# A change to a kernel

A Trainium2 kernel in raw Bass. Each change is traced through the code before it is run; then its result is given, and at the end why.

## The inputs

From the reference program:

~~~python
D_MODEL = 1024
BATCH = 1
SEQ = 1024
DEPTH = 1
D_LRU = 1024
LRU_HEADS = 16
LRU_BW = D_LRU // LRU_HEADS
RG_C = 8.0
CONV_K = 4
D_SSD = 1024
SSD_HEAD_DIM = 64
SSD_HEADS = D_SSD // SSD_HEAD_DIM
SSD_GROUPS = 4
SSD_STATE = 128
SSD_CHUNK = 128
SSD_CONV_DIM = D_SSD + 2 * SSD_GROUPS * SSD_STATE
D_MIX = D_LRU + D_SSD
IN_COLS = 2 * D_LRU + D_SSD + SSD_CONV_DIM + SSD_HEADS
MOE_GROUPS = 4
EXPERTS_PER_GROUP = 8
N_EXPERTS = MOE_GROUPS * EXPERTS_PER_GROUP
TOP_K = 2
D_EXPERT = 512
MOE_BLOCK = 128
EPS = 1e-6
kernel_name = "hybrid_rglru_ssd_hmoe_trunk"
~~~

The reference program's inputs, by name, type and shape:

~~~text
x: float32 [1, 1024, 1024]
norm_mix: float32 [1, 1024]
w_in: float32 [1, 1024, 5136]
lru_conv_w: float32 [1, 4, 1024]
lru_conv_b: float32 [1, 1024]
lru_wa: float32 [1, 16, 64, 64]
lru_ba: float32 [1, 16, 64]
lru_wx: float32 [1, 16, 64, 64]
lru_bx: float32 [1, 16, 64]
lru_lambda: float32 [1, 1024]
lru_norm: float32 [1, 1024]
ssd_conv_w: float32 [1, 4, 2048]
ssd_conv_b: float32 [1, 2048]
ssd_dt_bias: float32 [1, 16]
ssd_a_log: float32 [1, 16]
ssd_d: float32 [1, 16]
ssd_norm: float32 [1, 1024]
w_out: float32 [1, 2048, 1024]
norm_ffn: float32 [1, 1024]
w_coarse: float32 [1, 1024, 4]
b_coarse: float32 [1, 4]
w_fine: float32 [1, 4, 1024, 8]
b_fine: float32 [1, 4, 8]
w_gate: float32 [1, 32, 1024, 512]
w_up: float32 [1, 32, 1024, 512]
w_down: float32 [1, 32, 512, 1024]
final_norm: float32 [1024]
~~~

## The kernel

This version passes the check below. Parts that the changes do not touch are left out, as marked.

~~~python
from contextlib import ExitStack
import numpy as np
import concourse.bass as bass
from concourse import mybir
F32 = mybir.dt.float32
F32R = mybir.dt.float32r
I32 = mybir.dt.int32
ALU = mybir.AluOpType
ACT = mybir.ActivationFunctionType
AX_X = mybir.AxisListType.X
P = 128
D = 1024
SEQ = 1024
KT = D // P
TT = SEQ // P
NH = 16
HD = 64
NG = 4
CONV_K = 4
MG, EG = 4, 8
NE = MG * EG
DE = 512
EPS = 1e-6
DT_COL = 5 * D
GR = KT * P // 2
RAW, SPL = 5, 2
B_AT = 4
B_PER = 10
N_GR = B_AT + 8 * B_PER - 2
NR = MG + NE
MAX_OVER = 15
NBLK = NE + MAX_OVER + 1
CH = KT + DE // P
KD = DE // P
HL = 6
# ... lines 36 to 40 left out
PV = {}
# ... lines 42 to 44 left out
class Steps:
    def __init__(self, eng, sem):
        self.eng, self.sem, self.done, self.turn = eng, sem, 0, None
    def link(self, ins):
        ins.then_inc(self.sem, 1)
        self.done += 1
        self.eng.wait_ge(self.sem, self.done if self.turn is None else self.turn + self.done)
# ... lines 52 to 56 left out
def link(eng, ins, sem, value):
    ins.then_inc(sem, 1)
    eng.wait_ge(sem, value)
def wait(eng, sem, value):
    if not (isinstance(value, int) and value <= 0):
        eng.wait_ge(sem, value)
def turns(eng, first, count, body, st=None, per=0):
# ... lines 64 to 71 left out
def build(nc, a):
    with ExitStack() as ctx:
        def sb(name, shape, dt=F32):
            return ctx.enter_context(nc.sbuf_tensor(name, shape, dt))
        def sem(name):
            return ctx.enter_context(nc.semaphore(name))
# ... lines 78 to 81 left out
        h2_d, y_d = dram("h2_d", [SEQ, D]), dram("y_d", [2 * SEQ, D])
        ps = ctx.enter_context(nc.psum_tensor("ps", [P, 8, 512], F32))
        def pair(b):
            return ps[:, b:b + 2, :].rearrange("p b n -> p (b n)")
        pv = sb("pv", [P, NPV])
        ident = sb("ident", [P, P])
        ones = sb("ones", [P, P])
        prep = sb("prep", [P, 4, 8])
        eps = sb("eps", [P, 2])
        stat = sb("stat", [P, 8, 16])
# ... lines 92 to 100 left out
        mixer = ExitStack()
        def hold(stack, name, shape, dt=F32):
            return stack.enter_context(nc.sbuf_tensor(name, shape, dt))
        XBC = hold(mixer, "XBC", [P, 16, SEQ])
        HR = hold(mixer, "HR", [P, KT, SEQ])
        def area_of(tile):
            def area(at, *dims):
                n = int(np.prod(dims))
                assert at + n <= tile.shape[1], (at, dims)
                t = tile[:, at:at + n]
                if len(dims) == 2:
                    return t.rearrange("p (a b) -> p a b", b=dims[1])
                if len(dims) == 3:
                    return t.rearrange("p (a b c) -> p a b c", b=dims[1], c=dims[2])
                return t
# ... lines 116 to 122 left out
        area = area_of(tmp)
        TR, AA, TI, A2, G = (area(1024 * k, D) for k in range(5))
        raw = area(5120, RAW, GR)
        colv = area(7680, 3, TT, NH)
        decb = area(8064, TT, NH)
        wblk = area(8192, 2, P)
        xall = XBC[:, 6:14, :]
        xn = [HR[:, k, :] for k in range(2)]
        HF = [HR[:, 2 + k, :].rearrange("p (k n) -> p k n", n=P) for k in range(2)]
        junk = HR[:, 4, :]
        NS = TT * NH
        sv = {n: HR[:, 5, 136 * k:136 * (k + 1)] for k, n in
              enumerate(["v", "nab", "e", "s", "s2", "p", "out"])}
        hrow = junk[:, 0:2 * NH].rearrange("p (a b) -> p a b", b=NH)
# ... lines 137 to 162 stand in the diff
        ring_gu = sb("ring_gu", [P, KT, D])
        XB, YB, SGH = sb("XB", [P, D]), sb("YB", [P, D]), sb("SGH", [P, 2 * DE])
        SG, HID = SGH[:, 0:DE], SGH[:, DE:2 * DE]
        XTH, XTL = sb("XTH", [P, D], F32R), sb("XTL", [P, D], F32R)
        HTH, HTL = sb("HTH", [P, DE], F32R), sb("HTL", [P, DE], F32R)
        split_a = sb("split_a", [P, 2, D], F32R)
        late = sb("late", [P, 8, D])
        split_c = sb("split_c", [P, 6, D], F32R)
        stay = sb("stay", [P, 8448 + 2 * SPL * GR - 6 * D])
        ring = [ring_gu[:, j, :] if j < KT else ring_dn[:, j - KT, :] for j in range(CH)]
# ... lines 173 to 181 stand in the diff
        par_done, ones_ready, hrow_in = map(sem, ("par_done", "ones_ready", "hrow_in"))
        dev_ready, inv_ready, xn_ready, xt_ready, hf_ready, xh_ready, xl_ready = map(
            sem, ("dev_ready", "inv_ready", "xn_ready", "xt_ready", "hf_ready", "xh_ready",
                  "xl_ready"))
        vr_ready, vt_mm, acs_mm, row_mm, sp_arg, sp_exp, dt_ready, scr_out = map(
            sem, ("vr_ready", "vt_mm", "acs_mm", "row_mm", "sp_arg", "sp_exp", "dt_ready",
                  "scr_out"))
        g_in = [sem(f"g_in{k}") for k in range(RAW)]
        g_hi, g_lo, g_used = map(sem, ("g_hi", "g_lo", "g_used"))
        wblk_in, gt_mm, z_out = map(sem, ("wblk_in", "gt_mm", "z_out"))
        tap_u, tap_e, tap_o, u_ready, cv_e, cv_o = map(
            sem, ("tap_u", "tap_e", "tap_o", "u_ready", "cv_e", "cv_o"))
        gate_act, a2_act, m2_ready, sq_act, lru_done, silu_e, silu_o, g_act, lru_g, z_act = map(
            sem, ("gate_act", "a2_act", "m2_ready", "sq_act", "lru_done", "silu_e", "silu_o",
                  "g_act", "lru_g", "z_act"))
        xc_in, ea_in = sem("xc_in"), sem("ea_in")
        l_in = [sem("l_in0"), sem("l_in1")]
        zc_in = [sem("zc_in0"), sem("zc_in1")]
        ts_mm, st_mm, yo_mm, y_mm = map(sem, ("ts_mm", "st_mm", "yo_mm", "y_mm"))
        xw_ready, sm_ready, diff_ready, min_ready, e_ready, m_ready, st_upd, yt_done, comb = map(
            sem, ("xw_ready", "sm_ready", "diff_ready", "min_ready", "e_ready", "m_ready",
# ... lines 203 to 212 stand in the diff
        rt = late[:, :, :].rearrange("p a n -> p (a n)")
        at = [0]
        def route_tile(*dims):
            n = int(np.prod(dims))
            t = rt[:, at[0]:at[0] + n]
            at[0] += n
# ... lines 219 to 236 left out
        rt_arg, rt_exp, rk_in, rk_mm, ab_in, tab_mm, tab_ready = map(
            sem, ("rt_arg", "rt_exp", "rk_in", "rk_mm", "ab_in", "tab_mm", "tab_ready"))
        wch_in = [sem(f"wch_in{j}") for j in range(CH)]
        hi_made, lo_made, ch_used, xb_in, xb_mm, xt_hi, xt_lo, sg_act, hid_ready = map(
            sem, ("hi_made", "lo_made", "ch_used", "xb_in", "xb_mm", "xt_hi", "xt_lo", "sg_act",
                  "hid_ready"))
        hidt_mm, ht_hi, ht_lo, yb_act, y_out = map(
            sem, ("hidt_mm", "ht_hi", "ht_lo", "yb_act", "y_out"))
        YL = [late[:, 2 * p:2 * p + 2, :] for p in range(2)]
        FSQ = late[:, 6, :]
        yl_in = [sem("yl_in0"), sem("yl_in1")]
        x3_ready, dev3, o_ready, out_done = map(sem, ("x3_ready", "dev3", "o_ready", "out_done"))
# ... lines 249 to 252 left out
        def _(sp):
            for t in range(TT):
                sp.dma_start(xall[:, t, :], a["x"][t]).then_inc(x_in[t], 16)
# ... lines 256 to 268 left out
            with sp.Fori(1, 8) as i:
                for g in range(B_PER):
                    sp.wait_ge(g_lo, i * B_PER + (g + 1 - B_PER))
# ... lines 272 to 274 left out
                        blocks(i)
            for at in range(RAW + 7 * B_PER, N_GR):
                sp.wait_ge(g_lo, at + 1 - RAW)
# ... lines 278 to 294 stand in the diff
                        "(j q) s -> q j s", q=2)[q][:, bass.ds(c * P, P)
                        ].partition_broadcast(HD)).then_inc(ea_in, 16)
                wait(sp, comb, c - 1)
                sp.dma_start(ZC[p], z_d.rearrange("(j p) n -> p j n", p=P)[
                    :, :, bass.ds(c * P, P)]).then_inc(zc_in[p], 16)
            def two_chunks(i):
# ... lines 301 to 338 stand in the diff
                    load(j, e)
                for j in range(KT, CH):
                    sp.wait_ge(lo_made, e * CH + (DN_AT - 2 * CH + j + 1))
                    load(j, e - 1)
            for j in range(KT, CH):
                sp.wait_ge(lo_made, (NE - 1) * CH + DN_AT - CH + j + 1)
                sp.dma_start(ring[j], a["moe"][(NE - 1) * CH + j]).then_inc(wch_in[j], 16)
            sp.wait_ge(tab_ready, 1)
            n_over = sp.value_load(over_i[0:1, 15:16], min_val=0, max_val=MAX_OVER)
            with sp.Fori(0, MAX_OVER) as o:
                with sp.If(n_over > o):
                    e = sp.value_load(over_i[0:1, bass.ds(o, 1)], min_val=0, max_val=NE - 1)
                    for j in range(CH):
                        sp.wait_ge(lo_made, o * CH + (OVER_AT - CH + 1 + j))
# ... lines 353 to 361 left out
        def _(pe):
            def project(at, slot, bank):
                for q in range(2):
                    pe.wait_ge(g_lo, at + (q + 1))
                    w = (slot + q) % SPL
                    for k in range(KT // 2):
                        col = slice(k * P, (k + 1) * P)
                        kk = q * (KT // 2) + k
                        for n, (wp, x) in enumerate(((GH, XH), (GH, XL), (GL, XH))):
                            for h in range(2):
                                mm = pe.matmul(ps[:, bank + h, :], wp[:, w, col],
# ... lines 373 to 375 left out
                    mm.then_inc(g_used, 1)
            pe.wait_ge(const_in, 48)
            for t in range(TT):
# ... lines 379 to 381 left out
                for k in range(KT):
                    mm = pe.transpose(ps[:, 2 * (t % 2) + k // 4, (k % 4) * P:(k % 4 + 1) * P],
                                      xn[t % 2][:, k * P:(k + 1) * P], ident[:, :])
                mm.then_inc(xt_ready, 1)
# ... lines 386 to 388 left out
            for c in range(TT):
                mm = pe.transpose(ps[:, 4, c * NH:(c + 1) * NH], VR[:, c * P:(c + 1) * P],
                                  ident[0:NH, 0:NH])
            mm.then_inc(vt_mm, 1)
# ... lines 393 to 398 left out
            for c in range(TT):
                mm = pe.transpose(ps[0:NH, 6 + c // 4, (c % 4) * P:(c % 4 + 1) * P],
                                  colv[:, 0, c, :], ident[:, :])
            mm.then_inc(row_mm, 1)
            pe.wait_ge(sp_exp, 3)
            def turn(i):
                at = i * B_PER + B_AT
                wait(pe, gate_act, i * 2)
                project(at, 0, 4)
                wait(pe, g_act, i)
# ... lines 409 to 413 left out
                for g in range(2):
                    for h in range(2):
                        mm = pe.matmul(ps[:, 6 - 2 * g + h, :], wblk[:, g, :],
                                       HR[:, bass.ds(i, 1), h * 512:(h + 1) * 512].rearrange(
                                           "p a n -> p (a n)"), start=True, stop=True)
                    mm.then_inc(gt_mm, 1)
                pe.wait_ge(z_act, i + 1)
                project(at + 4, 0, 2)
                pe.wait_ge(cv_e, i + 1)
                project(at + 6, 0, 0)
                if not (isinstance(i, int) and i == 7):
                    pe.wait_ge(cv_o, i + 1)
# ... lines 426 to 433 stand in the diff
                for k in range(KT):
                    pe.transpose(ps[:, 2 + k // 4, (k % 4) * P:(k % 4 + 1) * P],
                                 XC[:, k, :], ident[:, :])
                for g in range(NG):
                    pe.transpose(ps[:, 4, g * P:(g + 1) * P], XC[:, KT + g, :], ident[:, :])
                for g in range(NG):
                    mm = pe.matmul(ps[:, 5, g * P:(g + 1) * P], XC[:, KT + g, :],
                                   XBC[:, 12 + g, bass.ds(c * P, P)], start=True, stop=True)
                mm.then_inc(ts_mm, 1)
                pe.wait_ge(xw_ready, c + 1)
                pe.wait_ge(bt_ready, c + 1)
                wait(pe, st_upd, c)
                for g in range(NG):
                    mm = pe.matmul(ps[:, 6 + g // 2, (g % 2) * 256:(g % 2 + 1) * 256],
                                   BT[:, g, :], XW[:, g * 256:(g + 1) * 256],
                                   start=True, stop=True)
                mm.then_inc(st_mm, 1)
                pe.wait_ge(sm_ready, c + 1)
                for j in range(KT):
                    mm = pe.matmul(ps[:, 4 + j // 4, (j % 4) * P:(j % 4 + 1) * P],
# ... lines 454 to 456 left out
                mm.then_inc(yo_mm, 1)
                pe.wait_ge(m_ready, c + 1)
                for h in range(NH):
                    j, q = h // 2, h % 2
                    mm = pe.matmul(ps[HD * q:HD * (q + 1), 2 + j // 4,
# ... lines 462 to 464 left out
                mm.then_inc(y_mm, 1)
            LP = [None]
            def two_chunks(i):
                for p in range(2):
                    LP[0] = L[p]
                    chunk(i * 2 + p)
# ... lines 471 to 495 stand in the diff
                    pe.wait_ge(ht2_act, t)
                for k in range(KT):
                    mm = pe.transpose(ps[:, 4 + k // 4, (k % 4) * P:(k % 4 + 1) * P],
                                      H2[t % 2][:, k * P:(k + 1) * P], ident[:, :])
                mm.then_inc(ht2_mm, 1)
            def route(t):
                pe.wait_ge(ht2_act, t + 1)
                if t >= 1:
                    pe.wait_ge(lg_done, t)
                for k in range(KT):
# ... lines 506 to 526 stand in the diff
            flat = lambda t: t.rearrange("p a b -> p (a b)")
            pe.matmul(ps[:, 7, 0:TT * NE], above, flat(r_sum), start=True, stop=False)
            pe.matmul(ps[:, 7, 0:TT * NE], ones[:, :], flat(r_pre), start=False, stop=True)
            pe.matmul(ps[:, 7, TT * NE:TT * NE + NE], ones[:, :], r_tot, start=True,
                      stop=True).then_inc(rk_mm, 1)
            pe.wait_ge(ab_in, 1)
            for n in range(2 * TT):
                mm = pe.matmul(ps[:, 7, 0:2 * NBLK], r_A[:, n, :],
                               r_B[:, n, :, :].rearrange("p a b -> p (a b)"),
                               start=(n == 0), stop=(n == 2 * TT - 1))
            mm.then_inc(tab_mm, 1)
            def turn_rows(count):
                pe.wait_ge(xb_in, count * 16)
                for k in range(KT):
                    mm = pe.transpose(ps[:, 2 + k // 4, (k % 4) * P:(k % 4 + 1) * P],
                                      XB[:, k * P:(k + 1) * P], ident[:, :])
                mm.then_inc(xb_mm, 1)
            def split_product(bank, hi, lo, k, at, slot, last):
                pe.wait_ge(lo_made, at + 1)
                rows = slice(k * P, (k + 1) * P)
                for n, (x, w) in enumerate(((hi, WH), (hi, WL), (lo, WH))):
                    for h in range(2):
                        mm = pe.matmul(ps[:, bank + h, :], x[:, rows],
                                       w[slot % HL][:, h * 512:(h + 1) * 512],
                                       start=(k == 0 and n == 0), stop=(last and n == 2))
                mm.then_inc(ch_used, 1)
# ... lines 553 to 562 left out
            def turn_hidden(b):
                pe.wait_ge(hid_ready, b + 1)
                for k in range(KD):
                    mm = pe.transpose(ps[:, 4, k * P:(k + 1) * P], HID[:, k * P:(k + 1) * P],
                                      ident[:, :])
                mm.then_inc(hidt_mm, 1)
# ... lines 569 to 586 left out
        def _(act):
            st = Steps(act, act_step)
            act.wait_ge(par_done, 1)
            for t in range(TT):
                act.wait_ge(x_in[t], 16)
# ... lines 592 to 600 left out
            for t in range(TT):
                if t >= 2:
                    act.wait_ge(xt_ready, t - 1)
                act.activation(xn[t % 2], xall[:, t, :], ACT.Copy,
                               scale=stat[:, 2, t:t + 1]).then_inc(xn_ready, 1)
# ... lines 606 to 609 left out
            act.wait_ge(g_used, 2)
# ... lines 611 to 621 left out
            act.activation(EA, pair(6)[0:NH, :], ACT.Exp).then_inc(sp_exp, 1)
# ... lines 623 to 625 left out
            def z_tile(i):
                link(act, act.activation(A2, pair(2), ACT.Silu), z_act, i + 1)
                act.dma_start(z_d.rearrange("(j p) n -> j p n", p=P)[bass.ds(i, 1)].rearrange(
                    "a p n -> p (a n)"), A2).then_inc(z_out, 16)
            act.wait_ge(g_used, 4)
# ... lines 631 to 633 left out
            def turn(i):
# ... lines 635 to 638 left out
                act.wait_ge(g_used, used + 2)
                link(act, act.activation(HR[:, bass.ds(i, 1), :].rearrange("p a n -> p (a n)"), pair(4), ACT.Identity, bias=param("lru_cb", i),
                                         scale=param("lru_cw", i, 24)), tap_u, i + 1)
                act.wait_ge(g_used, used + 4)
# ... lines 643 to 659 left out
                act.wait_ge(z_out, i * 16 + 16)
# ... lines 661 to 663 left out
                act.wait_ge(g_used, used + 6)
                link(act, act.activation(xbc(1), pair(2), ACT.Identity,
# ... lines 666 to 668 left out
                link(act, act.activation(two(1), two(1), ACT.Silu), silu_o, i + 1)
                act.wait_ge(g_used, used + 8)
                wait(act, lru_g, i)
                link(act, act.activation(G, pair(0), ACT.Gelu_apprx_tanh), g_act, i + 1)
                if not (isinstance(i, int) and i == 7):
                    act.wait_ge(g_used, used + 10)
                    z_tile(i + 1)
# ... lines 676 to 682 stand in the diff
            def chunk(c, p, last=False):
                act.wait_ge(ts_mm, c + 1)
                wait(act, st_mm, c)
                link(act, act.activation(BT.rearrange("p g n -> p (g n)"), ps[:, 4, :],
                                         ACT.Copy), bt_ready, c + 1)
                wait(act, accl, c)
                y = HR[:, bass.ds(c, 1), :].rearrange("p a n -> p (a n)")
# ... lines 690 to 695 stand in the diff
                                         XBC[:, 0:KT, bass.ds(c * P, P)], ACT.Square),
                     sqs, c + 1)
                if not last:
                    decay_exp(c + 1, 1 - p)
# ... lines 700 to 702 left out
            with act.Fori(1, 3) as i:
                chunk(i * 2, 0)
                chunk(i * 2 + 1, 1)
# ... lines 706 to 718 stand in the diff
                act.wait_ge(ht2_mm, t + 1)
                if t >= 1:
                    act.wait_ge(lg_mm, t)
                link(act, act.activation(H2T.rearrange("p k n -> p (k n)"), pair(4), ACT.Copy),
# ... lines 723 to 725 left out
            def to_hi(j, b, at, slot):
                act.wait_ge(wch_in[j], b * 16 + 16)
                if not (isinstance(at, int) and at < HL):
                    act.wait_ge(ch_used, at + (1 - HL))
                act.activation(WH[slot % HL], ring[j], ACT.Copy).then_inc(hi_made, 1)
            def gates(b, used):
                act.wait_ge(ch_used, used)
                if not (isinstance(b, int) and b == 0):
                    act.wait_ge(hid_ready, b)
                act.activation(SG, ps[:, 0, :], ACT.Silu).then_inc(sg_act, 1)
            def rows_hi(b):
                act.wait_ge(xb_mm, b + 1)
                act.activation(XTH[:, :], pair(2), ACT.Copy).then_inc(xt_hi, 1)
            def hidden_hi(b):
                act.wait_ge(hidt_mm, b + 1)
                act.activation(HTH[:, :], ps[:, 4, :], ACT.Copy).then_inc(ht_hi, 1)
            def rows_out(b, used):
# ... lines 743 to 750 stand in the diff
            for j in range(KT // 2):
                to_hi(j, 1, CH + GU_AT + j, GU_AT + j)
            hidden_hi(0)
            def turn(b, last):
                for j in range(KT // 2, KT):
                    to_hi(j, b, b * CH + (GU_AT + j), GU_AT + j)
                for j in range(KT, CH):
                    to_hi(j, b - 1, b * CH + (DN_AT - CH + j), DN_AT - CH + j)
                gates(b, b * CH + (GU_AT + KT))
                rows_hi(b + 1)
                if not last:
# ... lines 762 to 782 left out
            for t in range(TT):
# ... lines 784 to 786 left out
                if t % 4 == 3:
                    half = slice(t - 3, t + 1)
                    link(act, act.activation(stat[:, 5, half], stat[:, 4, half], ACT.Sqrt,
                                             bias=eps[:, 0:1], scale=1.0 / D), dev3, t // 4 + 1)
            for t in range(TT):
                act.wait_ge(o_ready, t + 1)
                act.dma_start(a["out"][t], X2[:, t, :]).then_inc(out_done, 16)
        @block.vector
        def _(dve):
# ... lines 796 to 802 left out
            def lower(t):
                dve.wait_ge(xh_ready, t + 1)
                cols = slice(t * P, (t + 1) * P)
                dve.tensor_tensor(XL[:, :, cols], HF[t % 2], XH[:, :, cols].bitcast(F32),
                                  ALU.subtract).then_inc(xl_ready, 1)
            for t in range(TT):
# ... lines 809 to 811 left out
                for j in range(2):
                    dve.tensor_tensor(
# ... lines 814 to 816 left out
                        .to_broadcast([P, 4, P]), ALU.mult).then_inc(hf_ready, 1)
# ... lines 818 to 831 left out
            cols = lambda name: pv[:, PV[name]:PV[name] + 8]
# ... lines 833 to 861 left out
            def taps(acc, bank, name, i, stride, last_sem, count, col=0):
                for back in (1, 2, 3):
                    w = param(name, i, stride * (3 - back) + col)
                    ins = dve.scalar_tensor_tensor(
# ... lines 866 to 869 left out
                    else:
                        link(dve, ins, last_sem, count)
            def turn(i):
                part = lambda t, j: lambda n: t[:, bass.ds(j, 1), n:].rearrange(
# ... lines 874 to 889 left out
                dve.wait_ge(g_act, i + 1)
                link(dve, dve.tensor_tensor(hr(0), hr(0), G, ALU.mult), lru_g, i + 1)
            turns(dve, 0, 8, turn, st, 8)
            dve.wait_ge(g_used, N_GR)
# ... lines 894 to 898 left out
            def chunk(c, p, turn, last=False):
                col = lambda q: colv[:, q, bass.ds(c, 1), :].rearrange(
                    "p a h -> p (a h)").unsqueeze(2).to_broadcast([P, NH, HD])
                dve.wait_ge(ts_mm, c + 1)
                wait(dve, y_mm, c)
# ... lines 904 to 919 left out
                dve.wait_ge(y_mm, c + 1)
# ... lines 921 to 935 left out
                dve.tensor_reduce(ACCS[:, bass.ds(c * P, P)],
                                  SQ.rearrange("p (k n) -> p n k", n=P), AX_X, ALU.add
                                  ).then_inc(accs, 1)
# ... lines 939 to 947 left out
            chunk(7, 1, 3, last=True)
            def logits(t):
                dve.wait_ge(lg_mm, t + 1)
                link(dve, dve.tensor_tensor(LG[:, t, :], ps[:, 6, 0:NR], nrow[:, 2 * D:],
# ... lines 952 to 967 stand in the diff
                    dve.wait_ge(h2_out[t % 2], 16 * (t // 2))
                    dve.wait_ge(ht2_mm, t - 1)
# ... lines 970 to 977 stand in the diff
                st.link(dve.tensor_reduce(mx, vals, AX_X, ALU.max))
                st.link(dve.tensor_tensor(eq, vals, b3(mx, w), ALU.is_equal))
                st.link(dve.tensor_tensor(pos, eq, falling[:, 0:w].unsqueeze(1)
                                          .to_broadcast([P, TT, w]), ALU.mult))
                st.link(dve.tensor_reduce(r_pm, pos, AX_X, ALU.max))
                st.link(dve.tensor_tensor(out, pos, b3(r_pm, w), ALU.is_equal))
            coarse, fine = LG[:, :, 0:MG], LG[:, :, MG:NR].rearrange("p t (g e) -> p t g e", e=EG)
            first_max(coarse, MG, r_cmax, r_eq, r_pos, r_oh)
            st.link(dve.tensor_tensor(r_exp[:, 0:TT * MG].rearrange("p (t g) -> p t g", g=MG),
                                      coarse, b3(r_cmax, MG), ALU.subtract))
            st.link(dve.tensor_tensor(r_fo, fine, r_oh.unsqueeze(3).to_broadcast(
# ... lines 989 to 1043 left out
            for k in range(2):
                half = r_B[:, k * TT:(k + 1) * TT, 1, :]
                ins = dve.tensor_tensor(half, half, b3(tokid, NBLK), ALU.mult)
# ... lines 1047 to 1064 left out
            def normed_rows(half):
                at = slice(4 * half, 4 * half + 4)
                dve.wait_ge(dev3, half + 1)
# ... lines 1068 to 1072 left out
            def to_lo(j, at, slot):
                dve.wait_ge(hi_made, at + 1)
                dve.tensor_tensor(WL[slot % HL], ring[j], WH[slot % HL].bitcast(F32),
                                  ALU.subtract).then_inc(lo_made, 1)
# ... lines 1077 to 1079 left out
            def rows_lo(b):
                dve.wait_ge(xt_hi, b + 1)
                dve.tensor_tensor(XTL[:, :], pair(2), XTH[:, :].bitcast(F32),
                                  ALU.subtract).then_inc(xt_lo, 1)
            def hidden_lo(b):
                dve.wait_ge(ht_hi, b + 1)
# ... lines 1086 to 1092 stand in the diff
            for j in range(KT // 2):
                to_lo(j, CH + GU_AT + j, GU_AT + j)
            hidden_lo(0)
            def turn(b, last):
# ... lines 1097 to 1102 left out
                if not last:
# ... lines 1104 to 1121 left out
            for t in range(TT):
                dve.wait_ge(yl_in[t % 2], 16 * (t // 2 + 1))
                for k in range(2):
                    ins = dve.scalar_tensor_tensor(X2[:, t, :], YL[t % 2][:, k, :],
# ... lines 1126 to 1129 left out
                    else:
                        ins.then_inc(x3_ready, 1)
# ... lines 1132 to 1135 left out
        def _(pool):
            st = Steps(pool, pool_step)
            def split(at, slot, loads):
                r, w = slot % RAW, slot % SPL
                pool.wait_ge(g_in[r], loads * 16)
                wait(pool, g_used, at + (1 - SPL))
                link(pool, pool.tensor_tensor(GH[:, w, :], raw[:, r, :],
                                        ones[:, 0:1].to_broadcast([P, GR]), ALU.mult),
                     g_hi, at + 1)
                pool.tensor_tensor(GL[:, w, :], raw[:, r, :], GH[:, w, :].bitcast(F32),
                                   ALU.subtract).then_inc(g_lo, 1)
            pool.wait_ge(ones_ready, 1)
            for at in range(B_AT):
                split(at, at, at // RAW + 1)
            def turn(i, count=B_PER):
                for g in range(count):
                    split(i * B_PER + (B_AT + g), B_AT + g,
                          i * (B_PER // RAW) + ((B_AT + g) // RAW + 1))
# ... lines 1154 to 1162 stand in the diff
                pool.wait_ge(l_in[p], turn * 16 + 16)
                link(pool, pool.tensor_tensor(
                    L[p], L[p], colv[:, 0, bass.ds(c, 1), :].rearrange("p a h -> p (a h)")
                    .unsqueeze(2).to_broadcast([P, NH, P]), ALU.subtract), diff_ready, c + 1)
            chunk_y = lambda c: XBC[:, 0:KT, bass.ds(c * P, P)]
            def chunk(c, p, turn, last=False):
                pool.wait_ge(xc_in, c * 16 + 16)
                y = chunk_y(c)
                link(pool, pool.tensor_tensor(y, y, wide("ssd_d"), ALU.mult), xd_ready, c + 1)
                if not last:
# ... lines 1173 to 1183 stand in the diff
                chunk(i * 2, 0, i)
# ... lines 1185 to 1194 stand in the diff
                    pool.wait_ge(xb_mm, b)
                st.link(pool.tensor_copy(idx_g[:, :], tab_i[:, 1, bass.ds(b, 1)]))
                pool.tensor_tensor(pad[:, 0:1], one, one, ALU.mult)
                pool.indirect_dma_start(
                    out=XB[:, :], out_offset=None, in_=h2_d,
                    in_offset=bass.IndirectOffsetOnAxis(ap=idx_g[:, 0:1], axis=0),
                    bounds_check=SEQ - 1, oob_is_err=False).then_inc(xb_in, 16)
            def scatter(b):
                pool.wait_ge(yb_act, b + 1)
                pool.wait_ge(y_out, b * 16)
                st.link(pool.tensor_copy(idx_s[:, :], tab_i[:, 0, bass.ds(b, 1)]))
# ... lines 1206 to 1227 left out
def kernel(**inputs):
# ... lines 1229 to 1232 left out
    w_in = f["w_in"][0]
# ... lines 1234 to 1240 left out
    win = tiles[order[:-1]].reshape(N_GR, P, GR)
    wblk = np.zeros((KT, P, 2, P), np.float32)
    for g, name in enumerate(("lru_wa", "lru_wx")):
        for q in range(2):
            s = slice(HD * q, HD * (q + 1))
            wblk[:, s, g, s] = f[name][0].reshape(KT, 2, HD, HD)[:, q]
    pv = np.concatenate([
        rows(f["norm_mix"][0]), rows(f["lru_conv_w"][0]), rows(f["lru_conv_b"][0]),
        rows(f["lru_ba"][0].reshape(-1)), rows(f["lru_bx"][0].reshape(-1)),
        rows(f["lru_lambda"][0]), rows(f["lru_norm"][0]), rows(f["ssd_norm"][0]),
# ... lines 1251 to 1257 stand in the diff
                           f["b_fine"][0].reshape(-1)])
    gu = np.stack([f["w_gate"][0].reshape(NE, KT, P, DE), f["w_up"][0].reshape(NE, KT, P, DE)],
                  axis=3).reshape(NE, KT, P, 2 * DE)
    moe = np.concatenate([gu, f["w_down"][0].reshape(NE, DE // P, P, D)], axis=1)
# ... lines 1262 to 1281 left out
~~~

## The check

Each version is built for the chip and then run in the instruction-level simulator with its race detector on. The run must end, and the outputs must be finite and agree with the reference within bounds. A version can fail by a data race, a semaphore race, a deadlock, NaN or inf, wrong values, a read of memory that it has not written, or a refusal by the build. The simulator fills memory that was never written with NaN and refuses most reads of bytes that still belong to an earlier tile.

## Change 1, to the kernel above

~~~diff
--- before.py
+++ after.py
@@ -137,26 +137,37 @@
         VR, ACS, EA = HR[0:NH, 6, :], HR[0:NH, 7, :], XBC[0:NH, 15, :]
         first.close()
         second = ExitStack()
-        c_hi = hold(second, "c_hi", [P, 16384])
+        c_hi = hold(second, "c_hi", [P, 8 * D])
+        YLH = hold(second, "YLH", [P, KT, SEQ], F32R)
         c_lo = hold(second, "c_lo", [P, 8448 + 2 * SPL * GR])
         area = area_of(c_hi)
         XDT, XW, SQL = area(0, D), area(1024, D), area(2048, D)
         BT, SM = area(3072, NG, P), area(3584, NG, P)
         EAB, STATE, YT, SQ = area(4096, KT, P), area(5120, D), area(6144, D), area(7168, D)
-        WO_S, WO_L = area(0, KT, D), area(8192, KT, D)
         area = area_of(c_lo)
         ZC = [area(1024 * k, KT, P) for k in range(2)]
         L = [area(2048, NH, P), area(8448, NH, P)]
         ACCL, ACCS = area(4096, D), area(5120, D)
         XC = area(6144, 12, P)
-        XR = [area(0, D), area(1024, D)]
-        H2 = [area(2048, D), area(3072, D)]
+        XR = [area(at, 512) for at in (0, 512, 1024, 1536, 4096, 4608, 5120, 5632)]
+        H2 = [area(0, D), area(1024, D)]
         H2T = area(4096, KT, P)
+        JUNK = area(5120, D)
+        wraw = area(6144, 3, 512)
         second.close()
+        mixer.close()
+        third = ExitStack()
+        YSL = hold(third, "YSL", [P, KT, SEQ], F32R)
+        hold(third, "over_x2", [P, KT, SEQ])
+        YLL = hold(third, "YLL", [P, KT, SEQ], F32R)
+        YSH = hold(third, "YSH", [P, KT, SEQ], F32R)
+        LW = hold(third, "LW", [P, 2, KT, 512], F32R)
+        hold(third, "over_h2", [P, 2048])
+        SW = hold(third, "SW", [P, 2, 2, 512], F32R)
+        third.close()
         iota, rowid1 = cst[:, 0:P], cst[:, P:P + 16]
         tokid, falling = cst[:, P + 16:P + 24], cst[:, P + 24:P + 32]
         above = cst[:, P + 32:2 * P + 32]
-        mixer.close()
         ring_dn = sb("ring_dn", [P, KD, D])
         split_b = sb("split_b", [P, 4, D], F32R)
         X2 = sb("X2", [P, TT, D])
@@ -173,9 +184,9 @@
         parts = [t[:, n, :] for t, m in ((split_a, 2), (split_b, 4), (split_c, 6))
                  for n in range(m)]
         WH, WL = parts[0::2], parts[1::2]
-        wr = stay[:, 0:KT * NR].rearrange("p (k n) -> p k n", n=NR)
-        LG = stay[:, 288:288 + TT * NR].rearrange("p (t n) -> p t n", n=NR)
-        nrow = stay[:, 576:576 + 2 * D + NR]
+        wr = stay[:, 1536:1536 + KT * NR].rearrange("p (k n) -> p k n", n=NR)
+        LG = stay[:, 1824:1824 + TT * NR].rearrange("p (t n) -> p t n", n=NR)
+        nrow = stay[:, 2112:2112 + 2 * D + NR]
         const_in, late_in = sem("const_in"), sem("late_in")
         x_in = [sem(f"x_in{t}") for t in range(TT)]
         act_step, dve_step, pool_step = sem("act_step"), sem("dve_step"), sem("pool_step")
@@ -203,10 +214,12 @@
                   "st_upd", "yt_done", "comb"))
         bt_ready, sql, accl, xd_ready, lru_w, sqs, accs, ssd_w = map(
             sem, ("bt_ready", "sql", "accl", "xd_ready", "lru_w", "sqs", "accs", "ssd_w"))
-        wo_in = [sem("wo_in0"), sem("wo_in1")]
-        xr_in = [sem("xr_in0"), sem("xr_in1")]
-        ss_mm, devo, invo = sem("ss_mm"), sem("devo"), sem("invo")
-        wol_mm, wos_mm, x2_l, x2_s = map(sem, ("wol_mm", "wos_mm", "x2_l", "x2_s"))
+        ylh_act, yll_done, ysh_act, ysl_done = map(
+            sem, ("ylh_act", "yll_done", "ysh_act", "ysl_done"))
+        w_in3 = [sem(f"w_in{k}") for k in range(3)]
+        w_hi, w_lo, w_used, pass_mm, last_mm, evac, x2_done = map(
+            sem, ("w_hi", "w_lo", "w_used", "pass_mm", "last_mm", "evac", "x2_done"))
+        ss_mm, devo = sem("ss_mm"), sem("devo")
         dev2, inv2, h2_ready = sem("dev2"), sem("inv2"), sem("h2_ready")
         h2_out = [sem("h2_out0"), sem("h2_out1")]
         ht2_mm, ht2_act, lg_mm, lg_done = map(sem, ("ht2_mm", "ht2_act", "lg_mm", "lg_done"))
@@ -278,17 +291,23 @@
                 granule(at, at)
             sp.dma_start(cst[:, :], a["cst"]).then_inc(late_in, 16)
             sp.wait_ge(scr_out, 32)
+            sp.wait_ge(g_lo, N_GR)
             sp.wait_ge(silu_e, 8)
-            sp.wait_ge(silu_o, 8)
+            sp.wait_ge(silu_o, 7)
             sp.wait_ge(z_out, 16 * 8)
-            sp.wait_ge(lru_g, 8)
-            sp.wait_ge(g_used, N_GR)
             def chunk_loads(c, p):
                 wait(sp, ts_mm, c)
                 sp.dma_start(XC, XBC[:, 0:12, bass.ds(c * P, P)]).then_inc(xc_in, 16)
+                if isinstance(c, int) and c == 0:
+                    sp.wait_ge(lru_done, 8)
+                elif isinstance(c, int) and c == 1:
+                    sp.wait_ge(g_used, N_GR)
                 wait(sp, y_mm, c - 1)
                 sp.dma_start(L[p], acs_d[:, bass.ds(c * P, P)].partition_broadcast(P)
                              ).then_inc(l_in[p], 16)
+                if isinstance(c, int) and c == 0:
+                    sp.wait_ge(g_used, N_GR)
+                    sp.wait_ge(lru_g, 8)
                 wait(sp, yt_done, c)
                 for q in range(2):
                     sp.dma_start(EAB[HD * q:HD * (q + 1)], ea_d.rearrange(
@@ -301,38 +320,46 @@
                 for p in range(2):
                     chunk_loads(i * 2 + p, p)
             two_chunks(0)
-            sp.dma_start(WO_L, a["wout"][:, 0:8, :]).then_inc(wo_in[0], 16)
             with sp.Fori(1, 4) as i:
                 two_chunks(i)
+            def w_granule(n):
+                sp.dma_start(wraw[:, n % 3, :], a["wout"][n]).then_inc(w_in3[n % 3], 16)
+            def x_half(m):
+                sp.dma_start(XR[m % 8], a["x"][m % 8][:, m // 8 * 512:(m // 8 + 1) * 512]
+                             ).then_inc(x_in[m % 8], 16)
+            sp.wait_ge(ts_mm, 8)
+            for n in range(3):
+                w_granule(n)
             sp.wait_ge(comb, 8)
-            sp.wait_ge(accs, 8)
-            sp.wait_ge(accl, 8)
-            sp.dma_start(WO_S, a["wout"][:, 8:16, :]).then_inc(wo_in[1], 16)
+            for m in range(4):
+                x_half(m)
             sp.dma_start(wr, a["wr"]).then_inc(late_in, 16)
             sp.dma_start(nrow, a["nrow"].partition_broadcast(P)).then_inc(late_in, 16)
+            sp.wait_ge(ss_mm, 1)
+            for m in range(4, 8):
+                x_half(m)
+            for n in range(3, 4 * KT):
+                sp.wait_ge(w_lo, n - 2)
+                w_granule(n)
+                if 8 <= n - 3 < 16:
+                    sp.wait_ge(evac, n - 10)
+                    x_half(n - 3)
+                if n == 26:
+                    sp.wait_ge(pass_mm, 16)
+                    for j in range(KT):
+                        sp.dma_start(ring[j], a["moe"][j]).then_inc(wch_in[j], 16)
             for t in range(TT):
-                if t >= 2:
-                    sp.wait_ge(x2_l, t - 1)
-                sp.dma_start(XR[t % 2], a["x"][t]).then_inc(xr_in[t % 2], 16)
-                if t >= 1:
-                    sp.wait_ge(h2_ready, t)
-                    sp.dma_start(h2_d[P * (t - 1):P * t, :], H2[(t - 1) % 2]).then_inc(
-                        h2_out[(t - 1) % 2], 16)
-            sp.wait_ge(h2_ready, TT)
-            sp.dma_start(h2_d[P * (TT - 1):, :], H2[(TT - 1) % 2]).then_inc(
-                h2_out[(TT - 1) % 2], 16)
-            sp.wait_ge(wol_mm, TT)
-            sp.wait_ge(wos_mm, TT)
+                sp.wait_ge(h2_ready, t + 1)
+                sp.dma_start(h2_d[P * t:P * (t + 1), :], H2[t % 2]).then_inc(h2_out[t % 2], 16)
+            sp.wait_ge(last_mm, TT)
+            for j in range(KT, CH):
+                sp.dma_start(ring[j], a["moe"][j]).then_inc(wch_in[j], 16)
             def load(j, e):
                 sp.dma_start(ring[j], a["moe"][bass.ds(e * CH + j, 1)].rearrange(
                     "a p n -> p (a n)")).then_inc(wch_in[j], 16)
             for j in range(KT):
-                sp.dma_start(ring[j], a["moe"][j]).then_inc(wch_in[j], 16)
-            for j in range(KT):
                 sp.wait_ge(lo_made, j + 1)
                 sp.dma_start(ring[j], a["moe"][CH + j]).then_inc(wch_in[j], 16)
-            for j in range(KT, CH):
-                sp.dma_start(ring[j], a["moe"][j]).then_inc(wch_in[j], 16)
             with sp.Fori(2, NE) as e:
                 for j in range(KT):
                     sp.wait_ge(lo_made, e * CH + (GU_AT - CH + j + 1))
@@ -426,8 +453,8 @@
                     project(at + 8, 0, 2)
             turns(pe, 0, 8, turn)
             pe.wait_ge(cv_o, 8)
-            pe.wait_ge(g_act, 8)
             pe.wait_ge(gate_act, 16)
+            pe.wait_ge(silu_o, 8)
             def chunk(c):
                 pe.wait_ge(xc_in, c * 16 + 16)
                 wait(pe, yt_done, c)
@@ -471,25 +498,54 @@
             two_chunks(0)
             with pe.Fori(1, 4) as i:
                 two_chunks(i)
+            pe.wait_ge(yll_done, 8)
+            pe.wait_ge(g_act, 8)
+            pe.wait_ge(yt_done, 8)
+            pe.wait_ge(st_upd, 8)
+            def product(n, t, bank, parts, w):
+                cols = slice(t * P, (t + 1) * P)
+                k = n % KT
+                for m, (y, wp) in enumerate(((parts[0], w[0]), (parts[0], w[1]),
+                                             (parts[1], w[0]))):
+                    mm = pe.matmul(ps[:, bank, :], y[:, k, cols], wp,
+                                   start=(k == 0 and m == 0), stop=(k == KT - 1 and m == 2))
+                return mm
+            split_w = lambda n: [SW[:, n % 2, q, :] for q in range(2)]
+            for k in range(2):
+                pe.wait_ge(w_lo, k + 1)
+                for t in range(TT - 1):
+                    product(k, t, t, (YLH, YLL), split_w(k))
             pe.wait_ge(accl, 8)
             pe.wait_ge(accs, 8)
-            for r, acc in enumerate((ACCL, ACCS)):
+            for q, acc in enumerate((ACCL, ACCS)):
                 for t in range(TT):
-                    mm = pe.matmul(ps[:, 6, r * TT + t:r * TT + t + 1],
+                    mm = pe.matmul(ps[:, 7, q * TT + t:q * TT + t + 1],
                                    acc[:, t * P:(t + 1) * P], ones[:, 0:1],
                                    start=True, stop=True)
             mm.then_inc(ss_mm, 1)
-            pe.wait_ge(lru_w, 8)
-            pe.wait_ge(ssd_w, 8)
             pe.wait_ge(devo, 1)
-            pe.wait_ge(late_in, 48)
-            def out_half(t, bank, y, w, signal):
-                for h in range(2):
-                    for k in range(KT):
-                        mm = pe.matmul(ps[:, bank + h, :], y[:, k, t * P:(t + 1) * P],
-                                       w[:, k, h * 512:(h + 1) * 512], start=(k == 0),
-                                       stop=(k == KT - 1))
-                mm.then_inc(signal, 1)
+            for k in range(2):
+                product(k, TT - 1, TT - 1, (YLH, YLL), split_w(k)).then_inc(w_used, 1)
+            for n in range(2, 3 * KT):
+                pe.wait_ge(w_lo, n + 1)
+                if n >= 2 * KT:
+                    pe.wait_ge(ysl_done, n % KT + 1)
+                for t in range(TT):
+                    if n % KT == 0:
+                        pe.wait_ge(evac, n - KT + t + 1)
+                    mm = product(n, t, t, (YLH, YLL) if n < 2 * KT else (YSH, YSL), split_w(n))
+                    if n % KT == KT - 1:
+                        mm.then_inc(pass_mm, 1)
+                if n % KT < KT - 1:
+                    mm.then_inc(w_used, 1)
+            def last_half(t, half):
+                for k in range(half * KT // 2, (half + 1) * KT // 2):
+                    if t == 0:
+                        pe.wait_ge(w_lo, 3 * KT + k + 1)
+                    mm = product(3 * KT + k, t, t % 2, (YSH, YSL),
+                                 [LW[:, q, k, :] for q in range(2)])
+                if half == 1:
+                    mm.then_inc(last_mm, 1)
             def turn_h2(t):
                 pe.wait_ge(h2_ready, t + 1)
                 if t >= 1:
@@ -506,21 +562,19 @@
                     mm = pe.matmul(ps[:, 6, 0:NR], H2T[:, k, :], wr[:, k, :],
                                    start=(k == 0), stop=(k == KT - 1))
                 mm.then_inc(lg_mm, 1)
-            pe.wait_ge(wo_in[0], 16)
-            for t in range(TT):
-                if t >= 1:
-                    pe.wait_ge(x2_l, t)
-                out_half(t, 0, HR, WO_L, wol_mm)
+            pe.wait_ge(evac, 3 * TT)
+            pe.wait_ge(late_in, 48)
+            for t in range(TT + 1):
+                if t < TT:
+                    if t >= 2:
+                        pe.wait_ge(x2_done, t - 1)
+                    last_half(t, 0)
+                if t >= 2:
+                    route(t - 2)
+                if t < TT:
+                    last_half(t, 1)
                 if t >= 1:
                     turn_h2(t - 1)
-                if t == 0:
-                    pe.wait_ge(wo_in[1], 16)
-                else:
-                    pe.wait_ge(x2_s, t)
-                out_half(t, 2, XBC, WO_S, wos_mm)
-                if t >= 1:
-                    route(t - 1)
-            turn_h2(TT - 1)
             route(TT - 1)
             pe.wait_ge(lg_done, TT)
             pe.wait_ge(rk_in, 1)
@@ -676,7 +730,6 @@
             turns(act, 0, 8, turn, st, 2)
             act.wait_ge(g_used, N_GR)
             act.wait_ge(lru_g, 8)
-            act.wait_ge(z_out, 16 * 8)
             def decay_exp(c, p):
                 act.wait_ge(min_ready, c + 1)
                 link(act, act.activation(L[p], L[p], ACT.Exp), e_ready, c + 1)
@@ -690,6 +743,8 @@
                 link(act, act.activation(SQL, y, ACT.Square), sql, c + 1)
                 link(act, act.activation(y, y, ACT.Copy, scale=param("lru_norm", c)),
                      lru_w, c + 1)
+                act.activation(YLH[:, bass.ds(c, 1), :].rearrange("p a n -> p (a n)"), y,
+                               ACT.Copy).then_inc(ylh_act, 1)
                 act.wait_ge(comb, c + 1)
                 wait(act, accs, c)
                 link(act, act.activation(SQ.rearrange("p (k n) -> p k n", n=P),
@@ -706,13 +761,17 @@
             chunk(6, 0)
             chunk(7, 1, last=True)
             act.wait_ge(ss_mm, 1)
-            link(act, act.activation(stat[:, 3, :], ps[:, 6, 0:2 * TT], ACT.Sqrt,
+            link(act, act.activation(stat[:, 3, :], ps[:, 7, 0:2 * TT], ACT.Sqrt,
                                      bias=eps[:, 0:1], scale=1.0 / D), devo, 1)
+            act.wait_ge(ssd_w, 8)
+            act.wait_ge(comb, 8)
+            for k in range(KT):
+                act.activation(YSH[:, k, :], XBC[:, k, :], ACT.Copy).then_inc(ysh_act, 1)
             for t in range(TT):
-                act.wait_ge(x2_s, t + 1)
+                act.wait_ge(x2_done, t + 1)
                 if t >= 1:
                     act.wait_ge(h2_ready, t)
-                st.link(act.activation(ACCS, X2[:, t, :], ACT.Square,
+                st.link(act.activation(JUNK, X2[:, t, :], ACT.Square,
                                        accum_out=stat[:, 0, t:t + 1]))
                 link(act, act.activation(stat[:, 1, t:t + 1], stat[:, 0, t:t + 1], ACT.Sqrt,
                                          bias=eps[:, 0:1], scale=1.0 / D), dev2, t + 1)
@@ -743,8 +802,11 @@
                 act.wait_ge(ch_used, used)
                 act.wait_ge(y_out, b * 16)
                 act.activation(YB[:, :], pair(5), ACT.Copy).then_inc(yb_act, 1)
+            act.wait_ge(lg_mm, TT)
+            for j in range(HL):
+                to_hi(j, 0, j, j)
             rows_hi(0)
-            for j in range(KT):
+            for j in range(HL, KT):
                 to_hi(j, 0, j, j)
             gates(0, KT)
             rows_hi(1)
@@ -952,16 +1014,30 @@
                                             ALU.add), lg_done, t + 1)
             dve.wait_ge(late_in, 48)
             dve.wait_ge(devo, 1)
-            link(dve, dve.reciprocal(stat[:, 4, :], stat[:, 3, :]), invo, 1)
+            st.link(dve.reciprocal(stat[:, 4, :], stat[:, 3, :]))
+            for k in range(KT):
+                dve.wait_ge(ysh_act, k + 1)
+                dve.tensor_tensor(YSL[:, k, :], XBC[:, k, :], YSH[:, k, :].bitcast(F32),
+                                  ALU.subtract).then_inc(ysl_done, 1)
+            for m in range(3 * TT):
+                t, cols = m % TT, slice(0, 512) if m // TT != 1 else slice(512, D)
+                x2 = X2[:, t, cols]
+                dve.wait_ge(pass_mm, m + 1)
+                if m < 2 * TT:
+                    dve.wait_ge(x_in[t], 16 * (m // TT + 2))
+                    ins = dve.scalar_tensor_tensor(x2, ps[:, t, :], stat[:, 4, t:t + 1], XR[t],
+                                                   ALU.mult, ALU.add)
+                else:
+                    dve.wait_ge(evac, m)
+                    ins = dve.scalar_tensor_tensor(
+                        x2, ps[:, t, :], stat[:, 4, TT + t:TT + t + 1], x2, ALU.mult, ALU.add)
+                ins.then_inc(evac, 1)
             for t in range(TT):
-                dve.wait_ge(wol_mm, t + 1)
-                dve.wait_ge(xr_in[t % 2], 16 * (t // 2 + 1))
-                link(dve, dve.scalar_tensor_tensor(X2[:, t, :], pair(0), stat[:, 4, t:t + 1],
-                                                   XR[t % 2], ALU.mult, ALU.add), x2_l, t + 1)
-                dve.wait_ge(wos_mm, t + 1)
-                link(dve, dve.scalar_tensor_tensor(X2[:, t, :], pair(2),
+                x2 = X2[:, t, 512:D]
+                dve.wait_ge(last_mm, t + 1)
+                link(dve, dve.scalar_tensor_tensor(x2, ps[:, t % 2, :],
                                                    stat[:, 4, TT + t:TT + t + 1],
-                                                   X2[:, t, :], ALU.mult, ALU.add), x2_s, t + 1)
+                                                   x2, ALU.mult, ALU.add), x2_done, t + 1)
                 dve.wait_ge(dev2, t + 1)
                 st.link(dve.reciprocal(stat[:, 2, t:t + 1], stat[:, 1, t:t + 1]))
                 if t >= 2:
@@ -970,8 +1046,9 @@
                 link(dve, dve.scalar_tensor_tensor(H2[t % 2], X2[:, t, :], stat[:, 2, t:t + 1],
                                                    nrow[:, 0:D], ALU.mult, ALU.mult),
                      h2_ready, t + 1)
-                if t >= 1:
-                    logits(t - 1)
+                if t >= 2:
+                    logits(t - 2)
+            logits(TT - 2)
             logits(TT - 1)
             b3 = lambda t, w: t.unsqueeze(2).to_broadcast([P, TT, w])
             def first_max(vals, w, mx, eq, pos, out):
@@ -1086,7 +1163,8 @@
                 dve.tensor_tensor(HTL[:, :], ps[:, 4, :], HTH[:, :].bitcast(F32),
                                   ALU.subtract).then_inc(ht_lo, 1)
             rows_lo(0)
-            for j in range(KT):
+            dve.wait_ge(lo_made, HL)
+            for j in range(HL, KT):
                 to_lo(j, j, j)
             hidden(0)
             rows_lo(1)
@@ -1154,9 +1232,6 @@
             with pool.Fori(0, 7) as i:
                 turn(i)
             turn(7, B_PER - 2)
-            pool.wait_ge(g_used, N_GR)
-            pool.wait_ge(lru_g, 8)
-            st.link(pool.memset(ACCL, 0.0))
             wide = lambda name: pv[:, PV[name]:PV[name] + KT].unsqueeze(2).to_broadcast(
                 [P, KT, P])
             def decays(c, p, turn):
@@ -1173,11 +1248,38 @@
                     decays(c + 1, 1 - p, turn + p)
                 pool.wait_ge(sql, c + 1)
                 link(pool, pool.tensor_tensor(ACCL, ACCL, SQL, ALU.add), accl, c + 1)
+                pool.wait_ge(ylh_act, c + 1)
+                part = lambda t: t[:, bass.ds(c, 1), :].rearrange("p a n -> p (a n)")
+                pool.tensor_tensor(part(YLL), part(HR), part(YLH).bitcast(F32),
+                                   ALU.subtract).then_inc(yll_done, 1)
+                if last:
+                    split_w(0)
+                    split_w(1)
                 pool.wait_ge(sqs, c + 1)
                 pool.tensor_tensor(pad[:, 0:1], ones[:, 0:1], ones[:, 0:1], ALU.mult)
                 y = chunk_y(c)
                 pool.tensor_tensor(y, y, wide("ssd_norm"), ALU.mult).then_inc(ssd_w, 1)
+            def split_w(n):
+                k, q, last = n % KT, n // KT, n >= 3 * KT
+                hi, lo = ((LW[:, q2, k, :] if last else SW[:, n % 2, q2, :]) for q2 in range(2))
+                pool.wait_ge(w_in3[n % 3], 16 * (n // 3 + 1))
+                if n < 2:
+                    pool.wait_ge(y_mm, 7)
+                elif not last:
+                    if (n - 2) % KT == KT - 1:
+                        pool.wait_ge(pass_mm, n - 1)
+                    else:
+                        pool.wait_ge(w_used, (n - 2) // KT * (KT - 1) + (n - 2) % KT + 1)
+                else:
+                    pool.wait_ge(pass_mm, 2 * TT)
+                raw_w = wraw[:, n % 3, :]
+                link(pool, pool.tensor_tensor(hi, raw_w, ones[:, 0:1].to_broadcast([P, 512]),
+                                              ALU.mult), w_hi, n + 1)
+                pool.tensor_tensor(lo, raw_w, hi.bitcast(F32), ALU.subtract).then_inc(w_lo, 1)
             decays(0, 0, 0)
+            pool.wait_ge(g_used, N_GR)
+            pool.wait_ge(lru_g, 8)
+            st.link(pool.memset(ACCL, 0.0))
             chunk(0, 0, 0)
             chunk(1, 1, 0)
             with pool.Fori(1, 3) as i:
@@ -1185,10 +1287,16 @@
                 chunk(i * 2 + 1, 1, i)
             chunk(6, 0, 3)
             chunk(7, 1, 3, last=True)
+            for n in range(2, 4 * KT):
+                split_w(n)
+            pool.wait_ge(last_mm, TT)
+            for j in range(HL):
+                pool.wait_ge(hi_made, j + 1)
+                pool.tensor_tensor(WL[j], ring[j], WH[j].bitcast(F32), ALU.subtract
+                                   ).then_inc(lo_made, 1)
             pool.wait_ge(tab_ready, 1)
             pool.wait_ge(h2_out[0], 16 * TT // 2)
             pool.wait_ge(h2_out[1], 16 * TT // 2)
-            pool.wait_ge(wos_mm, TT)
             one = ones[:, 0:1]
             def gather(b):
                 if not (isinstance(b, int) and b == 0):
@@ -1251,7 +1359,7 @@
         rows(f["ssd_conv_w"][0]), rows(f["ssd_conv_b"][0]),
         rows(np.repeat(f["ssd_d"][0], HD))], axis=1)
     hpar = np.stack([f["ssd_dt_bias"][0], f["ssd_a_log"][0]])
-    wout = f["w_out"][0].reshape(2 * KT, P, D).transpose(1, 0, 2)
+    wout = f["w_out"][0].reshape(2, KT, P, 2, 512).transpose(0, 3, 1, 2, 4).reshape(-1, P, 512)
     fine = f["w_fine"][0].transpose(1, 0, 2).reshape(D, NE)
     wr = np.concatenate([f["w_coarse"][0], fine], axis=1).reshape(KT, P, NR).transpose(1, 0, 2)
     nrow = np.concatenate([f["norm_ffn"][0], f["final_norm"], f["b_coarse"][0],
~~~

### Trace

1. Hunks in order.
- Tiles: `c_hi` shrinks to 8D and `YLH` is added. `third` overlays YSL, YLL, YSH, LW, SW. XR, H2, H2T, JUNK and wraw move within `c_lo`.
- `stay`: wr, LG and nrow shift by 1536.
- Semaphores: ylh_act to x2_done are added; the wo/xr/wol/wos/x2_l/x2_s family is removed.
- SP: the waits before chunk 0 change. There are 32 weight granules, 16 x halves, early ring loads, and h2 stores in a loop.
- PE: three passes run over eight banks. The last pass alternates banks 0/1, interleaved with turn_h2 and route.
- ACT: YLH and YSH copies, JUNK, and six early `to_hi` calls.
- DVE: YSL, 24 evacuations, and the last half.
- Pool: YLL, `split_w`, and six early low parts.
- Host: `wout` is reordered.

2. Addresses, in words from the mixer base. XBC is 0..16383, HR ..24575, c_hi ..32767, YLH ..40959, and c_lo 40960..51455. In `third`, YSL is 0, over_x2 8192, YLL 16384, YSH 24576, LW 32768, over_h2 40960 and SW 43008..45055. The later `sb` tiles are ring_dn 0, split_b 4096, X2 8192, ring_gu 16384, XB through split_a 24576..32767, late 32768, split_c 40960..47103 and stay 47104. So YLL lies on HR, YSL on XBC[0:8], LW on YLH, SW on L[0], and split_c on c_lo 0..6143. nrow ends at 2112+2084=4196, inside stay's 4352. wraw takes stay 0..1535, and wr starts at 1536.

3. Does the early chunk start overwrite live data? XC covers raw slots 2..4, and `sp.wait_ge(g_lo, N_GR)` closes that. L[0] covers TI and A2; its load follows `lru_done` 8 and z_out 128. The instruction behind lru_done is left out. L[1] covers GH/GL and EAB covers XH; both follow g_used N_GR. ZC and ACCL follow lru_g 8. PE now waits silu_o 8 before reading XBC 12..15. Chunks do not use banks 0/1, and `pe.wait_ge(g_act, 8)` precedes the passes.

4. In-place splits. Pool reads HR[c] and YLH[c] after ylh_act c+1, which follows the linked lru_w, and writes YLL[c] at the same addresses. DVE does likewise for YSL after ysh_act, and ACT enters those copies after ssd_w 8. YSH replaces the c_hi scratch after ss_mm, so both accumulators are final. PE reached ss_mm after yt_done 8 and st_upd 8. This closes.

5. SW slots. n=0,1 wait y_mm 7, the last read of L[0] (chunk 6). n=2 needs w_used 1, from product(0,7). n=8 needs 7, the number of increments for 0..6. n=9 needs pass_mm 8. n=10 needs w_used 8. n=17 needs pass_mm 16. n=23 needs w_used 20 = 14+6. n≥24 writes LW after pass_mm 16, when YLH is no longer read. wraw n waits w_lo n-2, so granule n-3 has been split. The counts close.

6. PSUM. n=0 starts banks 0..6. Bank 7 holds the 16 sums until devo, then product(0,7) starts it. At n=8, tile t waits evac t+1; at n=16 it waits 9+t. The last pass waits evac 24, and bank t%2 waits x2_done t-1. turn_h2 uses 4/5 and route uses 6. No bank overlaps an open group.

7. x halves. x_in reaches 16, 32, then 48, and DVE waits 32 for m<8 and 48 for m<16. The reload of m=8 happens at n=11 after evac 1; m=15 happens at n=18 after evac 8. Is there a cycle? SP at n=11 needs evac 1, hence pass_mm 1, hence w_lo 8, whose granules 0..7 are loaded. At n=18 it needs w_lo 16, which needs w_used 13; PE passes n=13 once evac 8 is there. No cycle.

8. Tail order. At PE t=2: last_half(2,0), route(0) with ht2_act 1, last_half(2,1), turn_h2(1). At t=3, route(1) needs lg_done 1, which DVE gives at its t=2 after h2(2). At t=8, route(6) needs lg_done 6 from DVE's t=7, whose last_mm 8 was signalled at PE t=7. ACT at t waits ht2_mm t+1 after giving dev2, and turn_h2(t) needs only h2_ready t+1. This closes.

9. Values. wout index n = r*16 + half*8 + k. The pass columns on DVE are 0:512, 512:D, 0:512, then 512:D, with scales t, t, TT+t, TT+t. These match. Each product carries hi·hi, hi·lo and lo·hi.

10. Ring loads. ring_gu over YLL waits pass_mm 16. ring_dn over YSL waits last_mm 8. Both follow the last read.

11. Early splits. parts are a0,a1,b0..b3,c0..c5, so WH = a0,b0,b2,c0,c2,c4 and WL = a1,b1,b3,c1,c3,c5. WH[3] = split_c[0] = c_lo 0..1023 = H2[0]. WL[3] = split_c[1] = c_lo 1024..2047 = H2[1]. H2[0] last holds tile 6 and H2[1] tile 7. SP stores both with `sp.dma_start(h2_d[P * t:P * (t + 1), :], H2[t % 2]).then_inc(h2_out[t % 2], 16)`. Who waits for those two reads before the overwrite?

12. ACT: `act.wait_ge(lg_mm, TT)`, then to_hi(3) waits wch_in[3] ≥ 16, a ring load issued at n=26, before any h2 store. lg_mm 8 follows h2_ready 8 and the PE transposes, not the stores' completion. DVE's h2_out waits stop at 48 on each semaphore (t=6 and t=7), which covers tiles 4 and 5; 64 is never required there. Pool: `pool.wait_ge(last_mm, TT)` and `hi_made` 4 precede the write to WL[3], while `pool.wait_ge(h2_out[0], 16 * TT // 2)` and its twin stand after that loop. In the earlier order, `rows_hi(0)` came first; it waited xb_mm 1, hence the gather, hence those h2_out waits. That chain is now behind the six splits.

13. Could queue order help? The Trainium skill's DMA page says only the full completion count shows that a transfer is done, and issue order on SP does not help here: the ring load that `to_hi(3)` waits for is issued before the h2 stores. Lines 723 to 725 and parts of the DVE routing code are left out. No printed wait on h2_out reaches ACT or Pool before the write.

14. Remaining new writes. WH[4] and WH[5] cover SW and H2T, whose PE reads precede lg_mm 8. WL[5] covers JUNK, past its last ACT use. The lo_made handover is ordered by `dve.wait_ge(lo_made, HL)`. rows_hi(0) precedes to_hi(6), which needs ch_used 1, so there is no hang.

15. Weighing. The product and tail counts close. The open fault is that the last two h2 stores read H2[0] and H2[1] while ACT writes WH[3] and Pool writes WL[3] over the same bytes with no completion wait between. The stores may well finish first in time, but nothing printed orders them, and a race detector judges ordering. Forecast: a data race in SBUF on the H2 / split_c bytes at the start of the expert phase.

Verdict before the run: it fails with a data race (chance of passing: 20 in 100).

### Result

The version failed with a data race.

~~~text
RaceCondition: Single-core race (core 0)
WRITE(split_c) without proper synchronization with prior op READ(c_lo) that updates h2_out0 to 64, but this WRITE only waited on h2_out0 >= 48. The prior op is SDMA packets on HWDGE queue of SP (qSPDynamicHW) engines 0,1,2,3,4,5,6,7,8,9,10,11,12,13,14,15 (#206 on engine 0).
Prior Instruction I-371 :  SP DMACopy wait:S[h2_ready]>=7 out=[dt.float32@h2_d_set+786432:[[1024, 128], [1, 1024]]] in=[dt.float32@c_lo_set:[[10496, 128], [1, 1024]]] queue=qSPDynamicHW mode=Copy oob_is_err=True cce_op=AluOpType.bypass single_packet=False ant_dge_precooked=True  update:S[h2_out0]+=16
Current Instruction I-4004 : ACT Activation wait:S[wch_in3]>=16 out=[dt.float32r@split_c_set:[[6144, 128], [1, 1024]]] in=[dt.float32@ring_gu_set+3072:[[8192, 128], [1, 1024]], 0, 1, 0] func=ActivationFunctionType.Copy  update:S[hi_made]++1
~~~

## Trying a fix

Steps 11 and 12 found it: I-371 is tile 6's store, raising `h2_out0` to 64; I-4004 is `to_hi(3)` into `split_c[0]`, covered only to 48. ACT must await 64 on both semaphores; `hi_made` 4 then also protects `WL[3]` over `H2[1]`.

~~~diff
--- before.py
+++ after.py
@@ -804,4 +804,6 @@
                 act.activation(YB[:, :], pair(5), ACT.Copy).then_inc(yb_act, 1)
             act.wait_ge(lg_mm, TT)
+            act.wait_ge(h2_out[0], 16 * TT // 2)
+            act.wait_ge(h2_out[1], 16 * TT // 2)
             for j in range(HL):
                 to_hi(j, 0, j, j)
~~~

Each semaphore receives four stores of 16, so 64 is reachable and means that all reads of its half have landed. SP issues the stores before any wait on `last_mm` or `lo_made`, so ACT cannot block them. Pool's write to `WL[3]` follows ACT through `hi_made` 4. No space is added. The remaining risk is a second fault in the expert phase, which the run had barely entered, or in a left-out line. Chance of passing: 85 in 100.

The patched version passed the check.

The run, in the simulator and not on a chip, confirms that the race is gone and that the count of 64 is reached on both semaphores without a deadlock. The patch cures the fault. It also makes `to_hi(0)` to `to_hi(2)`, which do not write over H2, wait for the stores. ACT's wait on `h2_out[1]` is one choice and not a must, as the try has it: ACT does not write over H2[1], so Pool could wait there itself before it writes `WL[3]`. No run tested the `h2_out[1]` wait alone. The printed lines show no further place to mend.

## Why change 1 failed

The rule, from the message and the Trainium skill's DMA page, is that only the full completion count shows that a transfer is done. PE's `lg_mm` proves that PE has finished with H2, not that the store has. Before the change, `rows_hi(0)` stood first and waited for Pool's gather, issued after both full waits. A chip has the same gap, so h2_d rows of tile 6 could receive weight values (not run).

The trace in hindsight. The forecast was right, and steps 11 and 12 decided it. Three details elsewhere are false, and none bears on the verdict. Step 1 says that H2T, JUNK and wraw move, but `H2T = area(4096, KT, P)` is unchanged and JUNK and wraw are new. Step 8 says that turn_h2(t) needs only h2_ready t+1, but for t >= 1 it also has `pe.wait_ge(ht2_act, t)`, which route(t-1) has already waited for in the same turn of the loop. Step 13 says that no printed wait on h2_out reaches ACT or Pool before the write, but DVE's waits for 48 do, through `h2_ready` and `lg_mm`, and the message counts 48 for ACT; what is missing is a wait for 64. The second pair that the trace names, Pool's WL[3] over H2[1], stood in the failing version, though the message does not name it. The patched version closes it through ACT's wait and `pool.wait_ge(hi_made, j + 1)`. Step 3 rests on left-out lines for the places of GH, GL and XH and for the instruction behind lru_done. The patched version's pass supports the closed steps on counts, tail order and values, in the simulator.

To carry over. When writes into a reused buffer are moved ahead of an instruction that waited indirectly, check that every DMA still reading the old bytes is proved complete before the write, as a wait for its last full count does; a wait on a compute reader of those bytes does not by itself cover the store.
